# A change to a kernel

A Trainium2 kernel in raw Bass. Each change is traced through the code before it is run; then its result is given, and at the end why.

## The inputs

From the reference program:

~~~python
D_MODEL = 1024
BATCH = 1
SEQ = 512
DEPTH = 1
PLE_DIM = 256
SB_HEADS = 8
SB_HEAD_DIM = 64
SB_BLOCK = 128
RET_HEADS = 8
RET_QK_DIM = 64
RET_V_DIM = 128
RET_CHUNK = 128
ROPE_BASE = 10000.0
D_FF = 2816
CONV_WIDTH = 3
EPS = 1e-6
SB_W = SB_HEADS * SB_HEAD_DIM
RET_QK_W = RET_HEADS * RET_QK_DIM
RET_V_W = RET_HEADS * RET_V_DIM
IN_SPLITS = (SB_W, SB_W, SB_W, RET_QK_W, RET_QK_W, RET_V_W, RET_V_W, D_MODEL, D_MODEL)
D_IN = SB_W * 3 + RET_QK_W * 2 + RET_V_W * 2 + D_MODEL * 2
kernel_name = "hybrid_stickbreak_retention_convglu_ple"
_drawn_inputs = setup_inputs
def setup_inputs(seed: int = 0) -> dict:
    key = jax.random.key(seed)
    ks = jax.random.split(key, 20)
    def nrm(k, shape, fan_in):
        return jax.random.normal(k, shape, jnp.float32) * (fan_in ** -0.5)
    def gain(k, shape):
        return 1.0 + 0.1 * jax.random.normal(k, shape, jnp.float32)
    L = DEPTH
    return {
        "x": jax.random.normal(ks[0], (BATCH, SEQ, D_MODEL), jnp.float32),
        "p": jax.random.normal(ks[1], (DEPTH, BATCH, SEQ, PLE_DIM), jnp.float32),
        "g_mix": gain(ks[2], (L, D_MODEL)),
        "w_in": nrm(ks[3], (L, D_MODEL, D_IN), D_MODEL),
        "sb_q_gain": gain(ks[4], (L, SB_HEADS, SB_HEAD_DIM)),
        "sb_k_gain": gain(ks[5], (L, SB_HEADS, SB_HEAD_DIM)),
        "ret_norm_gain": gain(ks[6], (L, RET_HEADS, RET_V_DIM)),
        "w_branch_sb": nrm(ks[7], (L, SB_W, D_MODEL), SB_W),
        "w_branch_ret": nrm(ks[8], (L, RET_V_W, D_MODEL), RET_V_W),
        "w_out": nrm(ks[9], (L, D_MODEL, D_MODEL), D_MODEL),
        "g_ffn": gain(ks[10], (L, D_MODEL)),
        "w_up": nrm(ks[11], (L, D_MODEL, 2 * D_FF), D_MODEL),
        "conv_w": nrm(ks[12], (L, CONV_WIDTH, D_FF), CONV_WIDTH),
        "conv_b": 0.02 * jax.random.normal(ks[13], (L, D_FF), jnp.float32),
        "w_down": nrm(ks[14], (L, D_FF, D_MODEL), D_FF),
        "g_ple": gain(ks[15], (L, D_MODEL)),
        "w_ple_gate": nrm(ks[16], (L, D_MODEL, D_MODEL), D_MODEL),
        "w_ple_proj": nrm(ks[17], (L, PLE_DIM, D_MODEL), PLE_DIM),
    }
def setup_inputs(seed=0):
    import zlib
    import numpy as np
    out = dict(_drawn_inputs(seed))
    spreads = {}
    factors = {'sb_q_gain': 3.773, 'sb_k_gain': 3.613, 'conv_b': 6.035, 'g_ple': 3.797}
    for name, (base, spread) in spreads.items():
        noise = np.random.default_rng([zlib.crc32(name.encode()), seed]).standard_normal(out[name].shape)
        drawn = base * np.exp(spread * noise) if base else spread * noise
        out[name] = __import__('jax').numpy.asarray(drawn.astype(out[name].dtype))
    for name, factor in factors.items():
        out[name] = (out[name] * factor).astype(out[name].dtype)
    return out
~~~

## The kernel

This version passes the check below. Parts that the changes do not touch are left out, as marked.

~~~python
from contextlib import ExitStack
import concourse.bass as bass
from concourse import mybir
F32 = mybir.dt.float32
F32R = mybir.dt.float32r
I32 = mybir.dt.int32
ALU = mybir.AluOpType
ACT = mybir.ActivationFunctionType
P = 128
SEQ = 512
D = 1024
KD = D // P
NT = SEQ // P
PAIRS = 4
# ... lines 15 to 23 left out
GATE0 = PAIRS * SLOTS
# ... lines 25 to 30 left out
PLET0 = DOWN0 + KD
T_H, T_YR, T_YS = 0, 8, 16
T_SBQ, T_SBK, T_SBV = 20, 21, 22
T_RQ, T_RK, T_RV = 23, 24, 25
T_AT = 27
T_YQ = 27
T_SQ = 31
T_FSQ = 30
T_SBE, T_RE = 14, 15
T_X0 = 8
T_M = 20
T_G = 8
T_P = 30
N_TILES = 32
A_X = 0
A_RAW, A_SQ, A_SQY, A_SWAP, A_Y = 0, 2, 3, 4, 5
A_FAC, A_COS, A_G, A_T = 9, 10, 12, 14
A_AT, A_CP = 14, 16
A_YE, A_YX = 16, 14
A_SG = (10, 14, 8)
A_RS, A_ACC, A_CONV, A_C, A_SQR, A_U = 8, 9, 10, 12, 13, 16
A_P = 14
A_S = (12, 5, 13, 6)
A_SNAP = 7
# ... lines 55 to 61 stand in the diff
G_MIX, G_FFN, G_PLE, G_RET, G_SBQ, G_SBK = 0, 8, 16, 24, 32, 36
N_GAIN = 40
def build(nc, xT, pT, w_in, w_a, w_b, w_out, w_up, w_down, w_pg, w_pp, g_mix, g_ffn, g_ple, g_ret, g_sbq, g_sbk,
          conv_w, conv_b, consts, decay, rope, outT):
    with ExitStack() as ctx:
        def sb(name, shape, dt):
            return ctx.enter_context(nc.sbuf_tensor(name, shape, dt))
        def sem(name):
            return ctx.enter_context(nc.semaphore(name))
        hi = sb("hi", [P, N_TILES, SEQ], F32R)
        lo = sb("lo", [P, N_TILES, SEQ], F32R)
        fs = sb("fs", [P, N_F32, SEQ], F32)
        fs_flat = fs[:, :, :].rearrange("p t n -> p (t n)")
        w_f = [sb(f"w_f{r}", [P, 8, P], F32) for r in range(RING)]
        hi_ring = sb("w_hi", [P, RING, 8, P], F32R)
        lo_ring = sb("w_lo", [P, RING, 8, P], F32R)
        w_hi = [hi_ring[:, r, :, :] for r in range(RING)]
        w_lo = [lo_ring[:, r, :, :] for r in range(RING)]
        cst = sb("cst", [P, N_CONST, P], F32)
        ones_r = sb("ones_r", [P, P], F32R)
        mrev = sb("mrev", [P, SEQ], F32)
        block_r = sb("block_r", [P, P], F32R)
        rfac = sb("rfac", [P, 1], F32)
        gain = sb("gain", [P, N_GAIN, 1], F32)
        cw = sb("cw", [P, 4, FB, 1], F32)
        eps = sb("eps", [P, 1], F32)
        eps_sq = sb("eps_sq", [P, 1], F32)
        bank = [ctx.enter_context(nc.psum_tensor(f"dense{b}", [P, SEQ], F32)) for b in range(3)]
        z = ctx.enter_context(nc.psum_tensor("z", [P, 2, SEQ], F32))
        aty = ctx.enter_context(nc.psum_tensor("aty", [P, 3, SEQ], F32))
        misc, ybank = aty[:, 0, :], aty[:, 2, :]
        s_wdma = [sem(f"s_wdma{r}") for r in range(RING)]
        s_whi, s_wlo, s_used = sem("s_whi"), sem("s_wlo"), sem("s_used")
        s_cst, s_gmix, s_gain, s_eps, s_cr = sem("s_cst"), sem("s_gmix"), sem("s_gain"), sem("s_eps"), sem("s_cr")
        s_x = [sem(f"s_x{i}") for i in range(4)]
        s_warm = sem("s_warm")
# ... lines 98 to 104 stand in the diff
        s_sq, s_stat, s_rs, s_nrm, s_nhi = sem("s_sq"), sem("s_stat"), sem("s_rs"), sem("s_nrm"), sem("s_nhi")
        s_sqhi, s_sqlo = sem("s_sqhi"), sem("s_sqlo")
        s_vt, s_vhi = sem("s_vt"), sem("s_vhi")
        s_swap, s_rmul, s_rot, s_rhi = sem("s_swap"), sem("s_rmul"), sem("s_rot"), sem("s_rhi")
        s_recip, s_fac = sem("s_recip"), sem("s_fac")
        s_misc = sem("s_misc")
        s_z, s_beta, s_f, s_scan, s_a = sem("s_z"), sem("s_beta"), sem("s_f"), sem("s_scan"), sem("s_a")
        s_tr, s_athi, s_atlo = sem("s_tr"), sem("s_athi"), sem("s_atlo")
        s_ysum, s_yshi, s_yslo = sem("s_ysum"), sem("s_yshi"), sem("s_yslo")
        s_ysraw, s_ysmove, s_ysadd = sem("s_ysraw"), sem("s_ysmove"), sem("s_ysadd")
        s_zr, s_zd, s_rahi, s_ralo, s_vr, s_yr = (sem("s_zr"), sem("s_zd"), sem("s_rahi"), sem("s_ralo"), sem("s_vr"),
                                                  sem("s_yr"))
        s_yraw, s_ysq, s_ystat, s_yrs = sem("s_yraw"), sem("s_ysq"), sem("s_ystat"), sem("s_yrs")
        s_yqhi, s_yqlo = sem("s_yqhi"), sem("s_yqlo")
        s_silu, s_yn, s_yf, s_yrhi, s_yrlo = sem("s_silu"), sem("s_yn"), sem("s_yf"), sem("s_yrhi"), sem("s_yrlo")
        s_gate, s_sig, s_madd, s_mhi, s_mlo = sem("s_gate"), sem("s_sig"), sem("s_madd"), sem("s_mhi"), sem("s_mlo")
        s_read = sem("s_read")
        s_hsum, s_tsum, s_thi, s_tlo = sem("s_hsum"), sem("s_tsum"), sem("s_thi"), sem("s_tlo")
        s_ssum, s_shi, s_form = sem("s_ssum"), sem("s_shi"), sem("s_form")
        s_prod, s_snap, s_comb = sem("s_prod"), sem("s_snap"), sem("s_comb")
        s_xt, s_rsq, s_rehi, s_relo, s_acc = sem("s_xt"), sem("s_rsq"), sem("s_rehi"), sem("s_relo"), sem("s_acc")
        s_rst, s_rln, s_rrs = sem("s_rst"), sem("s_rln"), sem("s_rrs")
        s_achi, s_aclo = sem("s_achi"), sem("s_aclo")
        s_w1hi, s_w1lo = sem("s_w1hi"), sem("s_w1lo")
        s_qdup, s_rdup, s_zero = sem("s_qdup"), sem("s_rdup"), sem("s_zero")
        s_fsq, s_fsqlo, s_xvar, s_fvar = sem("s_fsq"), sem("s_fsqlo"), sem("s_xvar"), sem("s_fvar")
        s_halo, s_c0, s_c1, s_c2, s_gelu = sem("s_halo"), sem("s_c0"), sem("s_c1"), sem("s_c2"), sem("s_gelu")
        s_g, s_ghi, s_glo = sem("s_g"), sem("s_ghi"), sem("s_glo")
        s_cw, s_p, s_phi, s_plo = sem("s_cw"), sem("s_p"), sem("s_phi"), sem("s_plo")
        s_pg, s_y, s_out = sem("s_pg"), sem("s_y"), sem("s_out")
        def x_squares(p):
            return (A_T, A_T + 2, A_G, A_T + 2)[p]
        def first_square(t):
            return fs[:, (A_RS, A_FAC)[t], :]
        def t_acc(n):
            return (T_SQ, T_G)[n - 1]
        def ple_place(m):
            return 2 * m - (1 if m == KD - 1 else 0), 2 * m + 1 + (1 if m == KD - 2 else 0)
        def ple_gate_row(m):
            return fs[:, A_U + (1 if m == KD - 1 else 0), :]
        def width(i):
            return SEQ - P * i
        def read(tile):
            return tile - (OUT0 - 17)
        def a_sq(j, t):
# ... lines 150 to 155 stand in the diff
            return P * (i + 1)
        def group(g):
            return ((3,), (2, 0), (1,))[g]
        def group_width(g):
            return (SEQ, SEQ, 2 * P)[g]
        def turned_from(g):
            return ((1, 2, 0, 3), (1, 2, 3, 0), (1, 0))[g]
        def turned_to(g):
            return ((slice(2, 5, 2), slice(8, 10)), (slice(1, 8, 2),), (slice(0, 7, 6),))[g]
        def atlo_of(j, kb):
            return 3 * j + (3, 3, 2, 1)[kb]
        def flat(t):
            return t[:, T_AT:T_AT + 5, :].rearrange("p t n -> p (t n)")
        def at_blocks(t):
            return flat(t).rearrange("p (h b c) -> p h b c", h=2, b=10)
        def at_row(t, hd, kb):
            first = 10 * hd + (5, 0, 3, 9)[kb]
            return flat(t)[:, first * P:first * P + width(kb)]
        def r_group(g):
            return ((0,), (1,), (2, 3))[g]
        def r_width(g):
            return (SEQ, 3 * P, 3 * P)[g]
        def r_pair(t, g):
            at = T_AT + 2 * (g % 2)
# ... lines 180 to 189 left out
        def other(hd):
# ... lines 191 to 195 left out
        def v_bank(j):
            return ybank if isinstance(j, int) else misc
# ... lines 198 to 225 left out
        block = ctx.enter_context(nc.Block())
        @block.sync
        def _(sp):
            def load(c, r, src, kt, first=False):
                if not first:
                    sp.wait_ge(s_wlo, c - 2)
                sp.dma_start(w_f[r][:, 0:kt, :], src).then_inc(s_wdma[r], 16)
            def load_x(i):
                sp.dma_start(fs[:, A_X + 2 * i:A_X + 2 * i + 2, :], xT[:, 2 * i:2 * i + 2, :]).then_inc(s_x[i], 16)
            load(0, 0, w_in[0], 8, first=True)
            for i in range(4):
                load_x(i)
            load(1, 1, w_in[1], 8, first=True)
            sp.dma_start(cst[:, :, :], consts).then_inc(s_cst, 16)
            load(2, 2, w_in[2], 8, first=True)
            sp.dma_start(fs[:, A_COS:A_COS + 2, :], rope[:, :, :]).then_inc(s_rope, 16)
            def load_fac(j):
                for hd in range(2):
                    sp.dma_start(fs[64 * hd:64 * hd + 64, A_FAC, :],
                                 decay[j][0, hd, :].partition_broadcast(64)).then_inc(s_dec, 16)
            for c in range(3, 8):
                load(c, c % RING, w_in[c], 8)
                if c == 6:
                    sp.wait_ge(s_stat, 2)
# ... lines 250 to 261 stand in the diff
            def double_rq(j):
                sp.wait_ge(s_rhi, 2 * j + 1)
                double(T_RQ, s_rdup)
            def double_sbq(j):
                sp.wait_ge(s_nhi, 2 * j + 1)
                double(T_SBQ, s_qdup)
# ... lines 268 to 279 stand in the diff
                    if s == 11:
                        double_sbq(j + 1)
                    pair_loads(j, s)
# ... lines 283 to 288 stand in the diff
            load(GATE0 + 3, 0, w_in[GATE0 + 3], 8)
            load(GATE0 + 4, 1, w_a[0], 4)
            load(GATE0 + 5, 2, w_b[0], 8)
            with sp.Fori(0, 2) as it:
                for mm in range(3):
                    c = MERGE0 + 12 * it + 4 * mm
                    m = 3 * it + (mm + 1)
                    load(c, (4 * mm) % RING, w_in[GATE0 + 2 + 2 * m], 8)
                    load(c + 1, (4 * mm + 1) % RING, w_in[GATE0 + 3 + 2 * m], 8)
                    load(c + 2, (4 * mm + 2) % RING, w_a[m], 4)
                    load(c + 3, (4 * mm + 3) % RING, w_b[m], 8)
            load(OUT0 - 2, 0, w_a[7], 4)
            load(OUT0 - 1, 1, w_b[7], 8)
            load(OUT0, OUT0 % RING, w_out[0], 8)
            with sp.Fori(0, 2) as it:
                for mm in range(3):
                    m = 3 * it + (mm + 1)
                    load(OUT0 + m, (OUT0 + 1 + mm) % RING, w_out[m], 8)
            load(OUT0 + 7, (OUT0 + 7) % RING, w_out[7], 8)
            load(UP0, UP0 % RING, w_up[0], 8)
            load(UP0 + 1, (UP0 + 1) % RING, w_up[1], 8)
            with sp.Fori(0, 7) as it:
                for q in range(6):
                    u = 6 * it + (2 + q)
                    load(UP0 + u, (UP0 + 2 + q) % RING, w_up[u], 8)
            with sp.Fori(0, KD) as m:
# ... lines 315 to 323 left out
            def store(m):
                sp.wait_ge(s_y, m + 1)
                sp.dma_start(outT[m], fs[:, A_X + m, :]).then_inc(s_out, 16)
            for m in range(KD - 2):
                load_pg(m)
                load_pp(m)
                if m >= 4:
                    store(m - 4)
            load_pg(6)
            load_pg(7)
            store(2)
            load_pp(6)
            load_pp(7)
            for m in range(3, KD - 2):
                store(m)
            sp.wait_ge(s_y, KD)
            sp.dma_start(outT[KD - 2], fs[:, A_X + KD - 2, :]).then_inc(s_out, 16)
            for half in range(2):
                cols = slice(half * SEQ // 2, (half + 1) * SEQ // 2)
                sp.wait_ge(s_y, KD + 1 + half)
                sp.dma_start(outT[KD - 1][:, cols], fs[:, A_X + KD - 1, cols]).then_inc(s_out, 16)
            sp.wait_ge(s_out, 16 * (KD + 1))
        @block.gpsimd
        def _(pool):
            for col, src, n in ((G_SBQ, g_sbq, 4), (G_SBK, g_sbk, 4), (G_RET, g_ret, 8), (G_FFN, g_ffn, 8),
                                (G_PLE, g_ple, 8)):
                pool.dma_start(gain[:, col:col + n, 0], src).then_inc(s_gain, 16)
            pool.dma_start(cw[:, 0:3, :, 0], conv_w).then_inc(s_cw, 16)
# ... lines 352 to 358 stand in the diff
        def _(pe):
            mm = nc.tensor.matmul
            def split3(out, w1, w0, x1, x0, start, stop, skip=False):
                mm(out, w1, x1, start=start, stop=False, skip_group_check=skip)
                mm(out, w1, x0, start=False, stop=False, skip_group_check=skip)
                return mm(out, w0, x1, start=False, stop=stop, skip_group_check=skip)
            def chunk(c, r, b, kt, tile0, hooks=None, k_first=0, last=True, before=None, halved=False, used=1):
                if halved:
                    pe.wait_ge(s_w1lo, 1)
                else:
                    pe.wait_ge(s_wlo, c + 1)
                out = bank[b][:, :]
                for k in range(kt):
                    if before and k in before:
                        pe.wait_ge(*before[k])
                    ins = split3(out, w_hi[r][:, k, :], w_lo[r][:, k, :], hi[:, tile0 + k, :],
                                 lo[:, tile0 + k, :], start=(k_first + k == 0), stop=(last and k == kt - 1))
                    if k == kt - 1:
                        ins.then_inc(s_used, used)
                    if hooks and k in hooks:
                        hooks[k]()
            def stat(w, src, done):
                return mm(misc, cst[:, w, :], fs[:, src, :], start=True, stop=True).then_inc(done, 1)
            def stat_qk(j, t, free):
# ... lines 383 to 422 left out
            def sb_scores(j, g):
                if g == 0:
                    pe.wait_ge(s_raw_done, RAWS * j + 2)
                    if not isinstance(j, int):
# ... lines 427 to 431 left out
                for i in group(g):
                    if isinstance(j, int):
                        ins = heads_scores(i, T_SBQ, T_SBK, slice(0, keys(i)), at)
                    else:
                        ins = stacked_scores(i, slice(0, keys(i)), at, T_SBK, T_SBE, T_SBQ)
                    at += keys(i)
                ins.then_inc(s_z, 1)
            def sb_turn(j, g):
                if g == 0:
                    if not isinstance(j, int):
# ... lines 442 to 445 left out
                pe.wait_ge(s_a, 3 * j + g + 1)
                for hd in range(2):
                    for to, kb in enumerate(turned_from(g)):
                        ins = nc.tensor.transpose(aty[:, hd, to * P:(to + 1) * P],
                                                  fs[:, A_AT + hd, kb * P:(kb + 1) * P], cst[:, C_IDENT, :])
                ins.then_inc(s_tr, 1)
            def sb_values(j, hd, kb):
                if hd == 0 and kb == NT - 1:
                    pe.wait_ge(s_raw_done, RAWS * j + 3)
                    if not isinstance(j, int):
# ... lines 456 to 532 left out
            def back(j, prev):
# ... lines 534 to 558 left out
                before = {k: (s_h, 1 + max(H_ORDER.index(x) for x in range(k + 1))) for k in range(KD)}
# ... lines 560 to 570 left out
            with pe.Fori(1, PAIRS) as j:
                front(j, j - 1, SLOTS * j)
                back(j, j - 1)
            last = PAIRS - 1
            front(PAIRS, last, GATE0, tail=True)
# ... lines 576 to 593 left out
            pe.wait_ge(s_yslo, PAIRS)
            branch_a(GATE0 + 4, 1, 1)
            pe.wait_ge(s_gate, 3)
            branch_b(GATE0 + 5, 2, 2, before={6: (s_yrlo, PAIRS)})
# ... lines 598 to 643 left out
            with pe.Fori(0, 2) as it:
# ... lines 645 to 655 left out
            with pe.Fori(0, 7) as it:
# ... lines 657 to 665 left out
            with pe.Fori(0, 2) as it:
# ... lines 667 to 690 left out
        def _(act):
# ... lines 692 to 703 left out
            def raw_square(p):
# ... lines 705 to 707 left out
                run(fs[:, rows:rows + 2, :], fs[:, A_X + 2 * p:A_X + 2 * p + 2, :], ACT.Square, s_xsq)
# ... lines 709 to 713 left out
            for k in range(KD):
# ... lines 715 to 718 left out
                run(hi[:, T_X0 + k, :], fs[:, A_X + k, :], ACT.Identity, s_xhi, scale=gain[:, G_MIX + k, :])
# ... lines 720 to 728 left out
            def evac(j, s):
                act.wait_ge(s_used, SLOTS * j + s + 1)
                if s in RAW_OF:
                    n = RAW_OF[s]
                    act.wait_ge(s_raw_done, RAWS * j + n - (1 if n > 1 else 2))
                    dst = fs[:, A_RAW + n % 2, :]
# ... lines 735 to 765 left out
            def high_qk(j, t):
                act.wait_ge(s_nrm, 2 * j + t + 1)
                raw = a_raw(j, t)
                if isinstance(j, int):
                    ins = nc.scalar.copy(hi[:, T_SBQ + t, :], fs[:, raw, :])
                else:
                    for hd in range(2):
                        ins = nc.scalar.copy(by_head(hd)[own(hd), T_SBQ + t, :], fs[own(hd), raw, :])
                ins.then_inc(s_nhi, 1)
            def high_rot(j, t):
                act.wait_ge(s_fac, 2 * j + t + 1)
                raw = A_RAW + (3 + t) % 2
                for hd in range(2):
                    ins = nc.scalar.copy(by_head(hd)[own(hd), T_RQ + t, :], fs[own(hd), raw, :])
                ins.then_inc(s_rhi, 1)
            def zero_half(tile):
                act.wait_ge(s_used, RAW_X)
                for hd in range(2):
                    run(by_head(hd)[other(hd), tile, :], fs[other(hd), A_COS, :], ACT.Identity, s_zero, scale=0.0)
# ... lines 785 to 793 left out
                act.wait_ge(s_yf, j + 1)
                nc.scalar.copy(hi[:, bass.ds(T_YR + 2 * j, 2), :], fs[:, A_Y:A_Y + 2, :]).then_inc(s_yrhi, 1)
            def r_high(j, g):
                act.wait_ge(s_zd, 3 * j + g + 1)
                if g < 2:
                    act.wait_ge(s_ysum, 2 * j + 2)
                else:
                    act.wait_ge(s_vr, 3 * j + 1)
                nc.scalar.copy(r_pair(hi, g), z[:, :, 0:r_width(g)]).then_inc(s_rahi, 1)
            def y_raw(j):
                act.wait_ge(s_vr, 3 * j + 3)
                nc.scalar.copy(fs[:, A_Y:A_Y + 2, :], aty[:, 1:3, :]).then_inc(s_yraw, 1)
            def y_square(j):
                act.wait_ge(s_yraw, j + 1)
                run(norm_y_pair(), fs[:, A_Y:A_Y + 2, :], ACT.Square, s_ysq)
            def y_square_high(j):
                act.wait_ge(s_ysq, j + 1)
                nc.scalar.copy(yq(hi), norm_y_pair()).then_inc(s_yqhi, 1)
            def sigmoid_tables():
                nc.scalar.preload_act_table_set("sigmoid_and_others")
            def silu(j):
                act.wait_ge(s_evac, EVACS * j + 7)
                g = fs[:, A_G:A_G + 2, :]
                run(g, g, ACT.Silu, s_silu)
# ... lines 818 to 823 stand in the diff
                to, src = slice(64 * hd, 64 * hd + 64), slice(64 - 64 * hd, 128 - 64 * hd)
                act.dma_start(fs[to, A_YX, :], fs[src, A_YE + hd, :]).then_inc(s_ysmove, 16)
            def y_high(j):
                act.wait_ge(s_ysadd, 2 * j + 2)
                nc.scalar.copy(hi[:, T_YS + j, :], fs[:, A_YE, :]).then_inc(s_yshi, 1)
            def sb_factors(j, g):
                act.wait_ge(s_z, 3 * j + g + 1)
                if g == 0 and not isinstance(j, int):
                    act.wait_ge(s_ysadd, 2 * j)
                if g or not isinstance(j, int):
                    act.wait_ge(s_tr, 3 * j + g)
                zz = z[:, :, 0:group_width(g)]
                run(fs[:, A_AT:A_AT + 2, 0:group_width(g)], zz, ACT.Sigmoid, s_beta)
                act.wait_ge(s_beta, 3 * j + g + 1)
                run(zz, zz, ACT.Sigmoid, s_f, scale=-1.0)
            def sb_high(j, g):
                act.wait_ge(s_tr, 3 * j + g + 1)
                first = 0
                for to in turned_to(g):
                    n = len(range(10)[to]) * P
                    ins = nc.scalar.copy(at_blocks(hi)[:, :, to, :],
                                         aty[:, 0:2, first:first + n].rearrange("p h (b c) -> p h b c", c=P))
                    first += n
                ins.then_inc(s_athi, 1)
            def ahead(j, s):
                q = s + 2
                high(3 * j + q // 3, q % 3)
            def start():
                ahead(0, 1)
                first_square_of(1)
                act.wait_ge(s_xst, 1)
                run(fs[:, A_G + 1, :], misc, ACT.Identity, s_xvar, scale=EPS * 64 / D)
                act.wait_ge(s_fsqlo, 1)
                run(fs[:, A_RS, :], misc, ACT.Ln, s_xln, scale=1.0 / D, bias=eps[:, :])
                ahead(0, 2)
                first_log(0)
                first_exp(0)
                first_log(1)
                first_exp(1)
                high_qk(0, 0)
                high_qk(0, 1)
                act.wait_ge(s_xln, 1)
                run(fs[:, A_RS, :], fs[:, A_RS, :], ACT.Exp, s_xrs, scale=-0.5)
# ... lines 867 to 873 stand in the diff
                high_rv(prev, 0)
                ahead(prev, 8)
                high_rv(prev, 1)
                y_move(prev, 1)
                r_high(prev, 0)
                ahead(j, 0)
                r_high(prev, 1)
                evac(j, 0)
                square_high(j, 0)
                ahead(j, 1)
                r_high(prev, 2)
                norm_qk(j, 0, 3 * j)
                evac(j, 1)
                square_high(j, 1)
                high_qk(j, 0)
                ahead(j, 2)
                y_raw(prev)
                norm_qk(j, 1, 3 * j + 1)
                high_qk(j, 1)
                evac(j, 2)
                y_square(prev)
            def first_back():
                sb_factors(0, 0)
                high_v(0)
                ahead(0, 3)
                high_h(0)
                high_h(1)
                ahead(0, 4)
                sb_high(0, 0)
                sb_factors(0, 1)
                high_h(2)
                high_h(4)
                ahead(0, 5)
                sb_high(0, 1)
                sb_factors(0, 2)
                high_h(3)
# ... lines 910 to 926 stand in the diff
                high_v(j)
                y_high(prev)
                norm_y(prev, 3 * j + 2)
                sigmoid_tables()
                sb_factors(j, 0)
                evac(j, 3)
                ahead(j, 4)
                evac(j, 4)
                sb_high(j, 0)
                sb_factors(j, 1)
                ahead(j, 5)
                evac(j, 5)
                ahead(j, 6)
                sb_high(j, 1)
                sb_factors(j, 2)
                sb_high(j, 2)
                evac(j, 6)
                high_y(prev)
                high_rot(j, 0)
                y_out(j, 0)
                ahead(j, 7)
                high_rot(j, 1)
                silu(j)
                y_move(j, 0)
# ... lines 951 to 953 left out
            with act.Fori(1, PAIRS) as j:
                front(j, j - 1)
                back(j, j - 1)
            last = PAIRS - 1
# ... lines 958 to 965 left out
            ahead(PAIRS, 0)
            r_high(last, 1)
            raw_gate(0)
            ahead(PAIRS, 1)
# ... lines 970 to 975 left out
            act.wait_ge(s_ysadd, 2 * PAIRS)
# ... lines 977 to 979 left out
            norm_y(last, 3 * PAIRS)
# ... lines 981 to 985 left out
            act.wait_ge(s_ystat, PAIRS)
# ... lines 987 to 1056 left out
            act.dma_start(fs[:, A_X:A_X + 8, :], xT).then_inc(s_xt, 16)
# ... lines 1058 to 1062 left out
            def residual(t, n, col):
                act.wait_ge(s_read, read(t))
                x = fs[:, A_X + n, :]
# ... lines 1066 to 1071 left out
            def norm_res(n):
                act.wait_ge(s_rst, n)
                run(fs[:, A_RS, :], misc, ACT.Ln, s_rln, scale=1.0 / D, bias=eps[:, :])
                act.wait_ge(s_rln, n)
                run(fs[:, A_RS, :], fs[:, A_RS, :], ACT.Exp, s_rrs, scale=-0.5)
            high((OUT0 + 3) // 3, (OUT0 + 3) % 3)
            residual(OUT0, 0, G_FFN)
            with act.Fori(0, 2) as it:
# ... lines 1080 to 1102 left out
            with act.Fori(0, 7) as it:
# ... lines 1104 to 1123 left out
            with act.Fori(0, 2) as it:
# ... lines 1125 to 1147 left out
        def _(dve):
            def tt(out, a, b, op, done):
                return nc.vector.tensor_tensor(out, a, b, op).then_inc(done, 1)
# ... lines 1151 to 1160 left out
            def raw_split(k):
                dve.wait_ge(s_xhi, k + 1)
                stt(lo[:, T_X0 + k, :], fs[:, A_X + k, :], gain[:, G_MIX + k, :], hi[:, T_X0 + k, :], ALU.mult,
# ... lines 1164 to 1181 left out
            tt(w_lo[1][:, 4:8, :], w_f[1][:, 4:8, :], w_hi[1][:, 4:8, :], ALU.subtract, s_wlo)
            dve.wait_ge(s_cst, 16)
            nc.vector.tensor_copy(block_r[:, :], cst[:, C_BLOCK, :]).then_inc(s_cr, 1)
            nc.vector.tensor_copy(ones_r[:, :], cst[:, C_ONES, :]).then_inc(s_cr, 1)
            dve.wait_ge(s_cr, 1)
            tt(mrev[:, 1:P + 1], cst[:, C_IDENT, ::-1], cst[:, C_IDENT, ::-1], ALU.mult, s_cr)
            stt(cst[:, C_NEGU, :], cst[:, C_NEGU, :], 1.0, cst[:, C_IDENT, :], ALU.add, ALU.add, s_cr)
            raw_sum(0)
            raw_sum(1)
            low(0, 2)
            raw_sum(2)
            raw_sum(3)
            def first_square_low(t):
                dve.wait_ge(s_fsq, 2 * t + 2)
                if t == 0:
                    dve.wait_ge(s_cr, 5)
                tt(lo[:, T_FSQ + t, :], first_square(t), hi[:, T_FSQ + t, :], ALU.subtract, s_fsqlo)
            first_square_low(0)
            low(1, 0)
            first_square_low(1)
            def scaled_gain():
                dve.wait_ge(s_gain, 16 * 5)
                g8 = gain[:, G_SBQ:G_SBQ + PAIRS, 0]
                nc.vector.tensor_scalar(g8, g8, 0.125, None, ALU.mult).then_inc(s_cr, 1)
# ... lines 1206 to 1211 stand in the diff
                    ALU.subtract, s_h)
            def evac_x(s):
                dve.wait_ge(s_used, s + 1)
                if s in RAW_OF:
                    if s == 2:
                        dve.wait_ge(s_raw_done, 1)
                    else:
                        dve.wait_ge(s_h, 2)
                    dst = v_raw(0, s)
                else:
                    dve.wait_ge(s_raw_done, 3)
                    dst = A_G + s - 5
                nc.vector.tensor_tensor(fs[:, dst, :], bank[s % 3][:, :], fs[:, A_RS, :],
                                        ALU.mult).then_inc(s_evac, 3 if s == 2 else 1)
            def square(j, t):
                dve.wait_ge(s_evac, EVACS * j + t + 1)
                r = fs[:, a_raw(j, t), :]
                if t == 1:
                    dve.wait_ge(s_nrm, 2 * j + 1)
                tt(fs[:, a_sq(j, t), :], r, r, ALU.mult, s_sq)
            def square_low(j, t):
                dve.wait_ge(s_sq, 2 * j + t - 1)
                dve.wait_ge(s_sqhi, 2 * j + t - 1)
                tt(lo[:, T_SQ, :], fs[:, A_SQ, :], hi[:, T_SQ, :], ALU.subtract, s_sqlo)
            def first_variance(t):
                dve.wait_ge(s_xvar, 1)
                dve.wait_ge(s_stat, t + 1)
                tt(fs[:, a_sq(0, t), :], fs[:, A_G + 1, :], z[:, t, :], ALU.add, s_fvar)
            def first_norm(t):
                dve.wait_ge(s_rs, t + 1)
                stt(fs[:, a_raw(0, t), :], bank[t][:, :], gain[:, (G_SBQ, G_SBK)[t], :], fs[:, a_sq(0, t), :],
                    ALU.mult, ALU.mult, s_nrm)
            def norm(j, t):
                dve.wait_ge(s_rs, 2 * j + t + 1)
                r = fs[:, a_raw(j, t), :]
                col = (G_SBQ, G_SBK)[t]
                stt(r, r, gain[:, col + j, :], fs[:, a_sq(j, t), :], ALU.mult, ALU.mult, s_nrm)
            def stacked_low(raw, tile, part):
                for hd in range(2):
                    t, x = by_head(hd), fs[own(hd), raw, :]
                    out = t[other(hd), tile, :] if part is None else t[own(hd), part, :]
                    ins = nc.vector.tensor_tensor(out, x, t[own(hd), tile, :], ALU.subtract)
                ins.then_inc(s_raw_done, 1)
            def low_qk(j, t):
                dve.wait_ge(s_nhi, 2 * j + t + 1)
                raw = a_raw(j, t)
                if isinstance(j, int):
                    tt(lo[:, T_SBQ + t, :], fs[:, raw, :], hi[:, T_SBQ + t, :], ALU.subtract, s_raw_done)
# ... lines 1260 to 1271 stand in the diff
                raw = fs[:, A_RAW + (3 + t) % 2, :]
                if t == 0:
                    dve.wait_ge(s_dec, 32 * (j + 1))
                    nc.vector.reciprocal(rfac[:, :], fs[:, A_FAC, SEQ - 1:SEQ]).then_inc(s_recip, 1)
                    dve.wait_ge(s_rot, 2 * j + 1)
                    tt(raw, raw, fs[:, A_FAC, :], ALU.mult, s_fac)
                else:
                    dve.wait_ge(s_recip, j + 1)
                    dve.wait_ge(s_rot, 2 * j + 2)
                    stt(raw, raw, rfac[:, :], fs[:, A_FAC, ::-1], ALU.mult, ALU.mult, s_fac)
            def low_rot(j, t):
                dve.wait_ge(s_rhi, 2 * j + t + 1)
                if t == 0 and isinstance(j, int):
                    dve.wait_ge(s_used, RAW_X)
                stacked_low(A_RAW + (3 + t) % 2, T_RQ + t, T_RE if t == 0 else None)
            def low_v(j):
                dve.wait_ge(s_vhi, 3 * j + 1)
                for hd in range(2):
                    ins = nc.vector.tensor_tensor(sb_v(hd)[:, :, 1, :], v_turned(j, hd), sb_v(hd)[:, :, 0, :],
                                                  ALU.subtract)
                ins.then_inc(s_raw_done, 1)
            def low_rv(j, half):
                dve.wait_ge(s_vhi, 3 * j + 2 + half)
                tt(rv_rows(lo, half), rv_bank(half), rv_rows(hi, half), ALU.subtract, s_raw_done)
            def r_masked(j, g):
# ... lines 1297 to 1299 left out
                tt(d, d, mask, ALU.mult, s_zd)
# ... lines 1301 to 1306 left out
            def y_norm(j):
                dve.wait_ge(s_yrs, j + 1)
                for hd in range(2):
                    y = fs[:, A_Y + hd, :]
                    col = G_RET + hd + 2 * j
                    stt(y, y, gain[:, col, :], norm_y_pair()[:, hd, :], ALU.mult, ALU.mult, s_yn)
            def y_swish(j):
# ... lines 1314 to 1316 left out
                tt(y, y, fs[:, A_G:A_G + 2, :], ALU.mult, s_yf)
            def low_y(j):
                dve.wait_ge(s_yrhi, j + 1)
                pair = bass.ds(T_YR + 2 * j, 2)
                tt(lo[:, pair, :], fs[:, A_Y:A_Y + 2, :], hi[:, pair, :], ALU.subtract, s_yrlo)
            def sb_weights(j, g):
                dve.wait_ge(s_f, 3 * j + g + 1)
                if g or not isinstance(j, int):
                    dve.wait_ge(s_a, 3 * j + g)
                if g == 0 and not isinstance(j, int):
                    dve.wait_ge(s_yslo, j)
                def scan(hd, to, width, last):
                    skip = 1 if to == 0 else 0
                    nc.vector.tensor_tensor_scan(fs[:, A_CP + hd, to + skip:to + width],
                                                 z[:, hd, last - skip:last - width:-1],
                                                 mrev[:, skip:width], 0.0, ALU.mult, ALU.max).then_inc(s_scan, 1)
# ... lines 1333 to 1339 left out
                a = fs[:, A_AT:A_AT + 2, 0:group_width(g)]
                tt(a, a, fs[:, A_CP:A_CP + 2, group_width(g) - 1::-1], ALU.mult, s_a)
# ... lines 1342 to 1349 left out
                    first += n
                ins.then_inc(s_atlo, 1)
            def y_add(j):
                dve.wait_ge(s_ysmove, 32 * (j + 1))
                for hd in range(2):
                    rows = slice(64 * hd, 64 * hd + 64)
                    tt(fs[rows, A_YE, :], fs[rows, A_YE + hd, :], fs[rows, A_YX, :], ALU.add, s_ysadd)
            def y_low(j):
                dve.wait_ge(s_yshi, j + 1)
                tt(lo[:, T_YS + j, :], fs[:, A_YE, :], hi[:, T_YS + j, :], ALU.subtract, s_yslo)
            def ahead(j, s):
                q = s + 2
                low(3 * j + q // 3, q % 3)
            def start():
                first_variance(0)
                first_variance(1)
                zero_column()
                scaled_gain()
                ahead(0, 2)
                dve.wait_ge(s_cr, 7)
                first_norm(0)
                first_norm(1)
                low_qk(0, 0)
                low_qk(0, 1)
# ... lines 1374 to 1381 stand in the diff
                ahead(0, 3)
                low_v(0)
                sb_low(0, 0)
                sb_weights(0, 1)
                low_h(0)
                ahead(0, 4)
                low_h(1)
                evac_x(3)
                sb_low(0, 1)
                sb_weights(0, 2)
                ahead(0, 5)
                evac_x(4)
                sb_low(0, 2)
# ... lines 1395 to 1400 stand in the diff
                low_h(5)
                rotate(0, 0)
# ... lines 1403 to 1412 stand in the diff
            def front(j, prev):
                low_rv(prev, 0)
                r_masked(prev, 0)
                ahead(prev, 8)
                r_low(prev, 0)
                low_rv(prev, 1)
                ahead(j, 0)
                r_masked(prev, 1)
                r_low(prev, 1)
                square(j, 0)
                square_low(j, 0)
                ahead(j, 1)
                r_masked(prev, 2)
                r_low(prev, 2)
                norm(j, 0)
                y_add(prev)
                square(j, 1)
                square_low(j, 1)
                low_qk(j, 0)
                ahead(j, 2)
                norm(j, 1)
                low_qk(j, 1)
                y_square_low(prev)
            def back(j, prev):
# ... lines 1437 to 1462 left out
            with dve.Fori(1, PAIRS) as j:
                front(j, j - 1)
                back(j, j - 1)
            last = PAIRS - 1
# ... lines 1467 to 1471 left out
            ahead(PAIRS, 0)
            r_masked(last, 1)
            r_low(last, 1)
            ahead(PAIRS, 1)
# ... lines 1476 to 1490 left out
            dve.wait_ge(s_fac, 2 * PAIRS)
# ... lines 1492 to 1529 left out
            dve.wait_ge(s_yf, PAIRS)
            form_sum(2, h11, form_raw(1), 3, 2)
            def branch(m, t, used, b, ring):
                g = fs[:, A_SG[ring] + t, :]
                dve.wait_ge(s_used, used)
                tt(g, bank[b][:, :], g, ALU.mult, s_read)
# ... lines 1536 to 1610 left out
            def residual(n, phase, col, used, b):
                x = fs[:, A_X + n, :]
# ... lines 1613 to 1616 left out
                stt(lo[:, T_H + n, :], x, gain[:, col + n, :], hi[:, T_H + n, :], ALU.mult, ALU.subtract,
# ... lines 1618 to 1620 left out
                if isinstance(n, int) and n == 0:
# ... lines 1622 to 1631 left out
            with dve.Fori(0, 2) as it:
# ... lines 1633 to 1638 left out
            cv, rs = fs[:, A_C, :], fs[:, A_RS, :]
            def gate_path(f, b):
                dve.wait_ge(s_used, UP0 + 2 * f + 1)
                tt(a_pad[:, 2:], bank[b][:, :], rs, ALU.mult, s_read)
                dve.wait_ge(s_c0, f + 1)
                stt(cv, a_pad[:, 1:SEQ + 1], cw[:, 1, f, :], cv, ALU.mult, ALU.add, s_c1)
                dve.wait_ge(s_c1, f + 1)
                stt(cv, a_pad[:, 0:SEQ], cw[:, 0, f, :], cv, ALU.mult, ALU.add, s_c2)
            def value_path(f, b):
                u = fs[:, A_U, :]
                dve.wait_ge(s_used, UP0 + 2 * f + 2)
                tt(u, bank[b][:, :], rs, ALU.mult, s_read)
                dve.wait_ge(s_gelu, f + 1)
                dve.wait_ge(s_read, read(UP0 + 1 + 2 * f))
                tt(u, u, cv, ALU.mult, s_g)
# ... lines 1654 to 1663 left out
            with dve.Fori(0, 7) as it:
# ... lines 1665 to 1684 left out
            with dve.Fori(0, 2) as it:
# ... lines 1686 to 1693 left out
            def ple_gate(m):
# ... lines 1695 to 1698 left out
                tt(ple_gate_row(m), bank[(PLET0 + at) % 3][:, :], rs, ALU.mult, s_read)
            def ple_out(m):
                at = ple_place(m)[1]
                x, t = fs[:, A_X + m, :], ple_gate_row(m)
                dve.wait_ge(s_pg, m + 1)
                dve.wait_ge(s_used, PLE0 + at + 1)
                tt(t, bank[(PLET0 + at) % 3][:, :], t, ALU.mult, s_read)
                dve.wait_ge(s_read, read(PLET0 + at))
                tt(x, x, t, ALU.add, s_y)
            def ple_out_half(m, half):
                n = 2 * (m - (KD - 2)) + half + 1
                cols = slice(half * SEQ // 2, (half + 1) * SEQ // 2)
                x, t = fs[:, A_X + m, cols], ple_gate_row(m)[:, cols]
                dve.wait_ge(s_pg, m + 1)
                dve.wait_ge(s_half, n)
                tt(t, half_bank(m, half), t, ALU.mult, s_halfm)
# ... lines 1715 to 1735 left out
def _constants(np):
# ... lines 1737 to 1744 left out
    heads = np.arange(2 * PAIRS)
# ... lines 1746 to 1748 left out
    decay = decay.reshape(PAIRS, 2, P, SEQ).transpose(0, 2, 1, 3).astype(np.float32)
# ... lines 1750 to 1755 left out
def kernel(**inputs):
# ... lines 1757 to 1762 left out
    for j in range(PAIRS):
# ... lines 1764 to 1771 left out
    laid = {
# ... lines 1773 to 1778 left out
        "g_ret": cols(a["ret_norm_gain"], 8), "g_sbq": cols(a["sb_q_gain"], PAIRS),
        "g_sbk": cols(a["sb_k_gain"], PAIRS),
# ... lines 1781 to 1793 left out
~~~

## The check

Each version is built for the chip and then run in the instruction-level simulator with its race detector on. The run must end, and the outputs must be finite and agree with the reference within bounds. A version can fail by a data race, a semaphore race, a deadlock, NaN or inf, wrong values, a read of memory that it has not written, or a refusal by the build. The simulator fills memory that was never written with NaN and refuses most reads of bytes that still belong to an earlier tile.

## Change 1, to the kernel above

~~~diff
--- before.py
+++ after.py
@@ -55,7 +55,7 @@
 HALF = SEQ // 2
 T_FORM = {1: 30, 2: 28, 4: 26}
 N_F32 = 18
-H_DVE = 4
+H_DVE, H_POOL = 4, 2
 H_ORDER = (0, 1, 2, 4, 3, 5, 6, 7)
 C_ONES, C_BLOCK, C_IDENT, C_NEGU, C_NEG1, C_MASK = range(6)
 N_CONST = 6
@@ -98,7 +98,7 @@
         s_xsq, s_xst, s_rope, s_dec = sem("s_xsq"), sem("s_xst"), sem("s_rope"), sem("s_dec")
         s_xhi, s_xlo, s_xacc = sem("s_xhi"), sem("s_xlo"), sem("s_xacc")
         s_half, s_halfm = sem("s_half"), sem("s_halfm")
-        s_hd = sem("s_hd")
+        s_hd, s_swapk = sem("s_hd"), sem("s_swapk")
         s_xln, s_xrs, s_hf, s_hhi, s_h = sem("s_xln"), sem("s_xrs"), sem("s_hf"), sem("s_hhi"), sem("s_h")
         s_evac = sem("s_evac")
         s_raw_done = sem("s_raw_done")
@@ -150,6 +150,8 @@
             return A_T + t if isinstance(j, int) else A_SQ
         def v_raw(j, s):
             return A_G if isinstance(j, int) and s == 2 and j == 0 else A_RAW + RAW_OF[s] % 2
+        def a_swap(j, t):
+            return (A_CP + 1, A_AT + 1)[t] if isinstance(j, int) and j == 0 else A_SWAP
         def a_raw(j, t):
             return A_G + t if isinstance(j, int) else A_RAW + t
         def keys(i):
@@ -250,12 +252,14 @@
                     load_fac(0)
             def swap_halves(j, t):
                 sp.wait_ge(s_evac, EVACS * j + 4 + t)
-                if t == 1:
+                if isinstance(j, int) and j == 0:
+                    sp.wait_ge(*((s_a, 3), (s_tr, 3))[t])
+                elif t == 1:
                     sp.wait_ge(s_rot, 2 * j + 1)
                 raw = A_RAW + (3 + t) % 2
                 for b in range(4):
-                    sp.dma_start(fs[32 * b:32 * b + 32, A_SWAP, :],
-                                 fs[32 * (b ^ 1):32 * (b ^ 1) + 32, raw, :]).then_inc(s_swap, 16)
+                    sp.dma_start(fs[32 * b:32 * b + 32, a_swap(j, t), :],
+                                 fs[32 * (b ^ 1):32 * (b ^ 1) + 32, raw, :]).then_inc((s_swap, s_swapk)[t], 16)
             def double(tile, done):
                 for hd in range(2):
                     sp.dma_start(by_head(hd)[other(hd), tile, :].bitcast(F32), by_head(hd)[own(hd), tile, :].bitcast(F32)).then_inc(done, 16)
@@ -268,12 +272,11 @@
             def pair_loads(j, s):
                 c = SLOTS * j + s + 5
                 if s == 4:
-                    sp.wait_ge(s_h, 4)
                     swap_halves(j, 0)
                 if s == 5:
                     swap_halves(j, 1)
                 load(c, (s + 5) % RING, w_in[c], 8)
-            with sp.Fori(0, PAIRS - 1) as j:
+            def pair(j):
                 for s in range(3, 3 + SLOTS):
                     if s == 7:
                         double_rq(j)
@@ -283,6 +286,9 @@
                     if s == 10:
                         sp.wait_ge(s_fac, 2 * j + 2)
                         load_fac(j + 1)
+            pair(0)
+            with sp.Fori(1, PAIRS - 1) as j:
+                pair(j)
             for s in range(3, 7):
                 pair_loads(PAIRS - 1, s)
             double_rq(PAIRS - 1)
@@ -352,7 +358,7 @@
             pool.dma_start(cw[:, 3, :, 0], conv_b).then_inc(s_cw, 16)
             pool.wait_ge(s_xrs, 1)
             pool.wait_ge(s_hd, H_DVE)
-            for n in H_ORDER[H_DVE:]:
+            for n in H_ORDER[H_DVE:H_DVE + H_POOL]:
                 x = fs[:, A_X + n, :]
                 nc.gpsimd.tensor_tensor(x, x, fs[:, A_RS, :], ALU.mult).then_inc(s_hf, 1)
         @block.tensor
@@ -818,6 +824,8 @@
                 ln_exp_tables()
             def y_out(j, hd):
                 act.wait_ge(s_ysum, 2 * j + hd + 1)
+                if hd and isinstance(j, int):
+                    act.wait_ge(s_rot, 1)
                 nc.scalar.copy(fs[:, A_YE + hd, :], ybank).then_inc(s_ysraw, 1)
             def y_move(j, hd):
                 act.wait_ge(s_ysraw, 2 * j + hd + 1)
@@ -867,7 +875,12 @@
                 sigmoid_tables()
             def high_h(k):
                 n = H_ORDER.index(k)
-                act.wait_ge(*((s_hd, n + 1) if n < H_DVE else (s_hf, n + 1 - H_DVE)))
+                if n < H_DVE:
+                    act.wait_ge(s_hd, n + 1)
+                elif n < H_DVE + H_POOL:
+                    act.wait_ge(s_hf, n + 1 - H_DVE)
+                else:
+                    act.wait_ge(s_hd, n + 1 - H_POOL)
                 nc.scalar.activation(hi[:, T_H + k, :], fs[:, A_X + k, :], ACT.Identity,
                                      scale=gain[:, G_MIX + k, :]).then_inc(s_hhi, 1)
             def front(j, prev):
@@ -910,17 +923,17 @@
                 high_h(5)
                 ahead(0, 6)
                 sb_high(0, 2)
-                high_h(6)
                 zero_half(T_RE)
                 y_out(0, 0)
+                high_h(6)
                 high_h(7)
                 silu(0)
                 y_move(0, 0)
                 y_out(0, 1)
                 high_rot(0, 0)
-                zero_half(T_SBE)
                 ahead(0, 7)
                 high_rot(0, 1)
+                zero_half(T_SBE)
             def back(j, prev):
                 y_square_high(prev)
                 ahead(j, 3)
@@ -1206,6 +1219,9 @@
             def zero_column():
                 dve.wait_ge(s_xacc, 4)
                 nc.vector.memset(fs[:, A_CP:A_CP + 2, 0:1], 0.0).then_inc(s_cr, 1)
+            def scaled_h(n):
+                x = fs[:, A_X + n, :]
+                tt(x, x, fs[:, A_RS, :], ALU.mult, s_hd)
             def low_h(k):
                 dve.wait_ge(s_hhi, H_ORDER.index(k) + 1)
                 stt(lo[:, T_H + k, :], fs[:, A_X + k, :], gain[:, G_MIX + k, :], hi[:, T_H + k, :], ALU.mult,
@@ -1260,12 +1276,12 @@
                 else:
                     stacked_low(raw, T_SBQ + t, T_SBE if t == 0 else None)
             def rotate(j, t):
-                dve.wait_ge(s_swap, 64 * (2 * j + t + 1))
-                raw, other = fs[:, A_RAW + (3 + t) % 2, :], fs[:, A_SWAP, :]
+                dve.wait_ge((s_swap, s_swapk)[t], 64 * (j + 1))
+                raw, other = fs[:, A_RAW + (3 + t) % 2, :], fs[:, a_swap(j, t), :]
                 tt(raw, raw, fs[:, A_COS, :], ALU.mult, s_rmul)
                 tt(other, other, fs[:, A_COS + 1, :], ALU.mult, s_rmul)
             def rotate_sum(j, t):
-                raw, other = fs[:, A_RAW + (3 + t) % 2, :], fs[:, A_SWAP, :]
+                raw, other = fs[:, A_RAW + (3 + t) % 2, :], fs[:, a_swap(j, t), :]
                 dve.wait_ge(s_rmul, 4 * j + 2 * t + 2)
                 tt(raw, raw, other, ALU.add, s_rot)
             def decayed(j, t):
@@ -1374,8 +1390,7 @@
                 dve.wait_ge(s_xrs, 1)
                 evac_x(2)
                 for n in H_ORDER[:H_DVE]:
-                    x = fs[:, A_X + n, :]
-                    tt(x, x, fs[:, A_RS, :], ALU.mult, s_hd)
+                    scaled_h(n)
                 dve.wait_ge(s_rope, 16)
             def first_back():
                 sb_weights(0, 0)
@@ -1395,6 +1410,8 @@
                 ahead(0, 6)
                 evac_x(5)
                 low_h(2)
+                scaled_h(6)
+                scaled_h(7)
                 low_h(4)
                 evac_x(6)
                 low_h(3)
@@ -1403,10 +1420,10 @@
                 rotate_sum(0, 0)
                 decayed(0, 0)
                 low_h(6)
-                low_h(7)
                 rotate(0, 1)
                 rotate_sum(0, 1)
                 decayed(0, 1)
+                low_h(7)
                 low_rot(0, 0)
                 ahead(0, 7)
                 low_rot(0, 1)
~~~

### Trace

1. Hunks in order.
- `H_DVE, H_POOL = 4, 2`: splits the eight in-place products `x*rs` between DVE and pool.
- `s_swapk`: new semaphore.
- `a_swap(j, t)`: pair 0 uses fs rows 17 and 15, other pairs row 4.
- `swap_halves`: pair 0 waits `s_a` 3 or `s_tr` 3; t=1 counts on `s_swapk`.
- `pair_loads`: loses `s_h` 4. The loop becomes `pair(0)` plus `Fori(1, PAIRS - 1)`.
- Pool: loops over `H_ORDER[4:6]`.
- `y_out`: gains `s_rot` 1 for hd=1.
- `high_h`: three-way wait.
- ACT `first_back`: `high_h(6)` moves behind `y_out(0, 0)`, `zero_half(T_SBE)` behind `high_rot(0, 1)`.
- DVE: `scaled_h`, new waits in `rotate`, `low_h(7)` behind `decayed(0, 1)`.

2. Counts for h. DVE's `start` runs `scaled_h` on 0, 1, 2, 4, so `s_hd` is 4. Pool takes 3 and 5, `s_hf` 1 and 2. DVE later does 6 and 7, `s_hd` 5 and 6. `high_h(3)` has n=4 and waits `s_hf` 1; `high_h(5)` n=5, `s_hf` 2; `high_h(6)` n=6, `s_hd` 5; `high_h(7)` n=7, `s_hd` 6. Each value names the right producer. Pool's `s_hd` 4 can only be met by the first four increments, all from one in-order queue.

3. Does `scaled_h(6)` overwrite a row somebody still reads raw? The raw readers are ACT's squares and `s_xhi` activations and DVE's `raw_split`. DVE passed `s_xrs` 1 in `start`, and ACT computes that after those reads; `raw_split` is covered too, since ACT first waits `s_fsqlo` 1, which DVE posts after `raw_split`. The product is read by ACT after `s_hd`, and by DVE's `low_h` after `s_hhi`, so the same-engine read-after-write has a semaphore chain through ACT.

4. Row 17 for swap t=0. Its last user is the scan and product of `sb_weights(0, 2)`: `tt(a, a, fs[:, A_CP:A_CP + 2, ...], ALU.mult, s_a)`, one increment per group, so `s_a` 3 is its completion. The source is row `A_RAW + 3 % 2` = 1, written by `evac_x(3)`. `s_evac` runs 3 (slot 2), 4, 5, so the wait for 4 is that write. The next writer of row 17 after `rotate(0, 0)` is `y_out(0, 1)`. It now waits `s_rot` 1, which `rotate_sum(0, 0)` posts after reading row 17. `y_out(0, 0)` writes row 16 only, and `y_move(0, 0)` row 14.

5. Does the zero column of row 17 survive? `zero_column` clears column 0 of rows 16 and 17, and the swap overwrites it. All three pair-0 groups are past it by `s_a` 3, and `y_out(0, 1)` overwrote the whole row before this change as well, so later pairs meet the same bytes.

6. Row 15 for swap t=1. Pair 0's `A_AT + 1` is last read by the group 2 transposes, which post `s_tr` 3; DVE's write of it precedes through `s_a`. Source row 0 is from `evac_x(4)`, `s_evac` 5. The next writer after `rotate(0, 1)` is `sb_factors(1, 0)` on ACT, after ACT's `high_rot(0, 1)`, which waits `s_fac` 2; DVE posts that after `rotate_sum(0, 1)`. Closed by `act.wait_ge(s_fac, 2 * j + t + 1)`.

7. Both pair-0 swaps may now be in flight together. Rows 1→17 and 0→15 are disjoint, and of these `rotate(0, 0)` touches 1 and 17 only. A shared semaphore would mix the DMA increments, but `s_swap` and `s_swapk` are separate, and each wait wants 64·(j+1), all four DMAs. The Trainium skill's DMA page says only the full count means landed; that is what is waited for. For pair 1, `swap_halves(1, 0)` waits `s_evac`, posted by ACT behind its `high_rot(0, ...)` waits, so no early increments reach pair 0's waits.

8. Removed waits. `s_h` 4 guarded row 4 (x4) from the pair-0 swap; that swap no longer uses row 4. Pair 1 writes row 4 after pair 1's evacuations, behind ACT's waits on `s_fac`, which DVE posts after `low_h(4)`. The t=1 wait on `s_rot` guarded the shared row and stays for j≥1, last pair included: j=3 is an int but not 0, so it takes `A_SWAP` and the `elif`.

9. SP loop. `pair(0)` then j=1, 2 covers the former 0, 1, 2. `w_in[c]` and `decay[1][0, hd, :]` with Python ints match forms already used.

10. Can SP's earlier blocking deadlock? At s=4 it waits `s_a` 3 before loading chunk 9. DVE reaches `sb_weights(0, 2)` after `ahead(0, 4)`, chunk 6; ACT's `sb_factors(0, 2)` follows `ahead(0, 5)`, chunk 7. Chunk 8 was loaded at s=3. At s=5 it waits `s_tr` 3; ACT's `sb_high(0, 2)` needs the same count before `ahead(0, 7)` splits chunk 9, so those transposes never depended on chunk 9. Neither wait needs a later load.

11. ACT and PE. PE waits `s_h` by k on its first h chunk. `high_h(6)` now follows `y_out(0, 0)`, which needs `s_ysum` 1. Could PE hold k=6 for `s_h` 7 before issuing head 0's values? Before the change `high_h(7)` already stood behind `y_out(0, 0)`, so `s_ysum` 1 precedes the k=7 wait. Only values issued exactly between k=6 and k=7 would close a cycle; PE's lines there are left out.

12. `low_h(7)` behind `decayed(0, 1)`: s_h 8 now needs `s_swapk` 64, hence `s_tr` 3 and `s_evac` 5. In the former order s_h 7 already stood behind `sb_high(0, 2)`, i.e. `s_tr` 3. No cycle. The `s_h` increments still follow 0, 1, 2, 4, 3, 5, 6, 7.

13. `y_out(0, 1)` waiting `s_rot` 1: DVE's path to it needs `high_h` 3 and 5 and chunk 6, all earlier on ACT. `high_h(7)` stands before `y_out(0, 1)`, so `low_h(7)` is not held by it either. `high_rot(0, 0)` follows, and DVE waits for it only in `low_rot(0, 0)`, after `low_h(7)`.

14. `zero_half(T_SBE)` moved later: `s_zero` increments keep their order, T_RE first. Tile 14 as SBE serves pair 1's stacked scores. PE's wait on it is unseen; a count of 4 would still be reached, since `ahead(0, 7)` and `high_rot(0, 1)` need nothing from pair 0's retention scores.

15. Weighing: no printed fault was found. The riskiest new access is the swap into row 17, closed by `s_a` 3 before it and `s_rot` 1 in `y_out`. The residual risk is the unseen place of head 0's values on PE against k=6. The forecast is that the version passes.

Verdict before the run: it passes the check (chance of passing: 82 in 100).

### Result

The version passed the check.

## Why change 1 passed

A near version failed with a semaphore race:

~~~text
SemaphoreRace: DVE (I-5009) waits for semaphore $142 s_swap >= 64, which can be met by SP (I-78) (incremented it to 16), SP (I-79) (incremented it to 32), SP (I-80) (incremented it to 48), SP (I-81) (incremented it to 64) and also by SP (I-81) (incremented it to 64), SP (I-86) (incremented it to 80), SP (I-87) (incremented it to 96), SP (I-88) (incremented it to 112): on hardware the wait may pass after either.
~~~

From that version to this one:

~~~diff
--- before.py
+++ after.py
@@ -99,5 +99,5 @@
         s_xhi, s_xlo, s_xacc = sem("s_xhi"), sem("s_xlo"), sem("s_xacc")
         s_half, s_halfm = sem("s_half"), sem("s_halfm")
-        s_hd = sem("s_hd")
+        s_hd, s_swapk = sem("s_hd"), sem("s_swapk")
         s_xln, s_xrs, s_hf, s_hhi, s_h = sem("s_xln"), sem("s_xrs"), sem("s_hf"), sem("s_hhi"), sem("s_h")
         s_evac = sem("s_evac")
@@ -260,5 +260,5 @@
                 for b in range(4):
                     sp.dma_start(fs[32 * b:32 * b + 32, a_swap(j, t), :],
-                                 fs[32 * (b ^ 1):32 * (b ^ 1) + 32, raw, :]).then_inc(s_swap, 16)
+                                 fs[32 * (b ^ 1):32 * (b ^ 1) + 32, raw, :]).then_inc((s_swap, s_swapk)[t], 16)
             def double(tile, done):
                 for hd in range(2):
@@ -1277,5 +1277,5 @@
                     stacked_low(raw, T_SBQ + t, T_SBE if t == 0 else None)
             def rotate(j, t):
-                dve.wait_ge(s_swap, 64 * (2 * j + t + 1))
+                dve.wait_ge((s_swap, s_swapk)[t], 64 * (j + 1))
                 raw, other = fs[:, A_RAW + (3 + t) % 2, :], fs[:, a_swap(j, t), :]
                 tt(raw, raw, fs[:, A_COS, :], ALU.mult, s_rmul)
~~~

The riskiest place is pair 0's two half swaps. The second swap used to wait for `s_rot` 1, so the first was always consumed before it began. It now waits only for `s_evac` 5 and `s_tr` 3, and goes to row 15 while the first goes to row 17. Nothing holds it back until the first has landed.

The near version sent all eight DMAs to `s_swap`. The message shows `wait_ge` 64 met by I-78 to I-81, but also with help from I-86, I-87 and I-88, which likely belong to the second swap. Some of those increments could stand in for missing ones of the first swap, and `rotate(0, 0)` could then read row 17 before its data arrived. The skill's DMA page describes this hazard for DMAs in flight that share one semaphore, so the message and the page agree.

`.then_inc((s_swap, s_swapk)[t], 16)` and `dve.wait_ge((s_swap, s_swapk)[t], 64 * (j + 1))` give each swap its own count: four DMAs of 16 make 64 per pair. Pair 1 cannot add early, because its evacuations stand behind ACT's `s_fac` waits. In the starting kernel, `sp.wait_ge(s_rot, 2 * j + 1)` protected the shared semaphore.

On a chip. No chip run of this version is shown, and a pass in the simulator leaves that open.

The trace in hindsight. The forecast was right. Step 7 decided it: both pair-0 swaps may be in flight, and separate semaphores with the full count of 64 close that.

Step 13 is false where it says DVE's path needs "high_h 3 and 5 and chunk 6". Before `rotate_sum(0, 0)` DVE also runs `ahead(0, 6)`, which is chunk 8, and waits for `s_swap` 64. ACT splits chunk 8 before `sb_high(0, 2)`, so the conclusion stands.

Step 11 left the place of head 0's values on PE open; the run ended, so no deadlock is there. Steps 3, 4, 6 and 14 rest partly on left-out lines: the early ACT reads, `RAW_OF`, the rows of `norm_y_pair` and PE's wait for the zeroed half. The pass settles these for the simulator only.

To carry over. When a change lets two DMA groups overlap that a consumer's wait used to keep apart, check not only that their rows differ but that no semaphore wait meant for one group alone can be met by a mixture of their increments.
